# A change to a kernel

A Trainium2 kernel in Tile for eight cores. Each change is traced through the code before it is run; then its result is given, and at the end why.

## The inputs

From the reference program:

~~~python
D_MODEL = 1024
BATCH = 1
SEQ = 256
DEPTH = 2
HEAD_DIM = 64
ATT_WIDTH = D_MODEL // 2
ATT_HEADS = ATT_WIDTH // HEAD_DIM
SG_WIDTH = D_MODEL // 4
SG_GROUPS = 4
SG_GROUP_DIM = SG_WIDTH // SG_GROUPS
CONV_WIDTH = D_MODEL // 4
MIX_WIDTH = ATT_WIDTH + SG_WIDTH + CONV_WIDTH
Q_OFF = 0
K_OFF = Q_OFF + ATT_WIDTH
V_OFF = K_OFF + ATT_WIDTH
SGU_OFF = V_OFF + ATT_WIDTH
SGV_OFF = SGU_OFF + SG_WIDTH
CA_OFF = SGV_OFF + SG_WIDTH
CG_OFF = CA_OFF + CONV_WIDTH
IN_COLS = CG_OFF + CONV_WIDTH
MOBA_BLOCK = 256
MOBA_TOPK = 3
Q_CHUNK = 128
SG_CHUNK = 128
CONV_TAPS = 31
ROPE_THETA = 10000.0
N_EXPERTS = 16
N_EXPERT_GROUPS = 4
EXPERTS_PER_GROUP = N_EXPERTS // N_EXPERT_GROUPS
TOP_K = 2
D_EXPERT = D_MODEL // 2
LN_EPS = 1e-5
NEG = -1e30
DEEPNORM_ALPHA = (2.0 * DEPTH) ** 0.25
DEEPNORM_BETA = (8.0 * DEPTH) ** -0.25
kernel_name = "hymba_moba_gmlp_conformer_grouped_moe"
_drawn_inputs = setup_float32
def setup_float32(seed: int = 0) -> dict:
    key = jax.random.key(0)
    ks = jax.random.split(key, 24)
    f32 = jnp.float32
    nrm = lambda k, shape, sc: jax.random.normal(k, shape, f32) * sc
    gain = lambda k, shape: 1.0 + 0.02 * jax.random.normal(k, shape, f32)
    return {
        "x": jax.random.normal(ks[0], (BATCH, SEQ, D_MODEL), f32),
        "ln_in_g": gain(ks[1], (D_MODEL,)),
        "ln_in_b": nrm(ks[2], (D_MODEL,), 0.02),
        "w_in": nrm(ks[3], (DEPTH, D_MODEL, IN_COLS), D_MODEL ** -0.5),
        "w_out": nrm(ks[4], (DEPTH, MIX_WIDTH, D_MODEL), MIX_WIDTH ** -0.5 * DEEPNORM_BETA),
        "sg_ln_g": gain(ks[5], (DEPTH, SG_WIDTH)),
        "sg_ln_b": nrm(ks[6], (DEPTH, SG_WIDTH), 0.02),
        "sg_w": nrm(ks[7], (DEPTH, SG_GROUPS, SG_CHUNK, SG_CHUNK), SG_CHUNK ** -0.5),
        "sg_b": gain(ks[8], (DEPTH, SG_GROUPS, SG_CHUNK)),
        "conv_w": nrm(ks[9], (DEPTH, CONV_TAPS, CONV_WIDTH), CONV_TAPS ** -0.5),
        "conv_b": nrm(ks[10], (DEPTH, CONV_WIDTH), 0.02),
        "conv_ln_g": gain(ks[11], (DEPTH, CONV_WIDTH)),
        "conv_ln_b": nrm(ks[12], (DEPTH, CONV_WIDTH), 0.02),
        "ln_mix_g": gain(ks[13], (DEPTH, D_MODEL)),
        "ln_mix_b": nrm(ks[14], (DEPTH, D_MODEL), 0.02),
        "w_router": nrm(ks[15], (D_MODEL, N_EXPERTS), D_MODEL ** -0.5),
        "router_bias": nrm(ks[16], (N_EXPERTS,), 0.01),
        "w_gate": nrm(ks[17], (DEPTH, N_EXPERTS, D_MODEL, D_EXPERT), D_MODEL ** -0.5),
        "w_up": nrm(ks[18], (DEPTH, N_EXPERTS, D_MODEL, D_EXPERT), D_MODEL ** -0.5),
        "w_down": nrm(ks[19], (DEPTH, N_EXPERTS, D_EXPERT, D_MODEL), D_EXPERT ** -0.5 * DEEPNORM_BETA),
        "ln_ffn_g": gain(ks[20], (DEPTH, D_MODEL)),
        "ln_ffn_b": nrm(ks[21], (DEPTH, D_MODEL), 0.02),
    }
def setup_float32(seed=0):
    import zlib
    import numpy as np
    out = dict(_drawn_inputs(seed))
    spreads = {}
    factors = {'sg_ln_g': 14.596,
     'sg_ln_b': 17.202,
     'sg_b': 4.627,
     'conv_b': 3.012,
     'conv_ln_g': 4.413,
     'conv_ln_b': 8.0}
    for name, (base, spread) in spreads.items():
        noise = np.random.default_rng([zlib.crc32(name.encode()), seed]).standard_normal(out[name].shape)
        drawn = base * np.exp(spread * noise) if base else spread * noise
        out[name] = __import__('jax').numpy.asarray(drawn.astype(out[name].dtype))
    for name, factor in factors.items():
        out[name] = (out[name] * factor).astype(out[name].dtype)
    return out
def setup_inputs():
    return {k: jnp.asarray(v).astype(jnp.bfloat16) for k, v in setup_float32(0).items()}
~~~

## The kernel

This version passes the check below. Parts that the changes do not touch are left out, as marked.

~~~python
import numpy as np
import ml_dtypes
from concourse import mybir
import concourse.bass as bass
BF = mybir.dt.bfloat16
F32 = mybir.dt.float32
I32 = mybir.dt.int32
ALU = mybir.AluOpType
ACTF = mybir.ActivationFunctionType
AX = mybir.AxisListType
GROUPS = [list(range(8))]
ALL = ("core_a", "core_b", "hbm")
ALPHA = float((2.0 * 2) ** 0.25)
EPS = 1e-5
C_GELU = 0.7978845608028654
def input_shard_spec():
    return {
        "x": (None, ALL, None),
        "sg_w": (None, None, ("core_b", "hbm"), None),
        "sg_b": (None, None, ("core_b", "hbm")),
        "w_gate": (None, ALL, None, None),
        "w_up": (None, ALL, None, None),
        "w_down": (None, ALL, None, None),
    }
def _consts():
# ... lines 26 to 29 left out
    iota = np.tile(np.arange(1, 129, dtype=np.float32)[None, :], (128, 1))
    cmask = np.where(q[None, :] <= q[:, None], 0.0, -1e30).astype(np.float32)
    cb = np.concatenate([cmask, tri, iota], axis=1).astype(bf)
    inv = 10000.0 ** (-np.arange(32, dtype=np.float32) / 32)
    ang = np.arange(256, dtype=np.float32)[:, None] * inv[None, :]
# ... lines 35 to 37 left out
    s64 = np.concatenate([-sin, sin], 0)
    rope = np.concatenate(
        [np.concatenate([c64 * 0.125, c64], 0), np.concatenate([s64 * 0.125, s64], 0)], axis=1
    ).astype(np.float32)
    pid, t, hf, c, r, p = np.ogrid[:8, :32, :2, :2, :4, :16]
    m = (c == pid // 4) & (32 * r + 16 * hf + p <= 32 * (pid % 4) + t)
    return ident.astype(bf), cb, rope, m.reshape(256, 256).astype(np.float32).astype(bf)
def kernel(tc, ins, outs):
    nc = tc.nc
    id_np, cb_np, rope_np, tril_np = _consts()
    id_d = nc.inline_tensor(id_np, name="k_id")
    cb_d = nc.inline_tensor(cb_np, name="k_cb")
    rope_d = nc.inline_tensor(rope_np, name="k_rope")
    tril_d = nc.inline_tensor(tril_np, name="k_tril")
    pid = nc.partition_id()
# ... lines 53 to 59 left out
    ):
        V, S, G, T = nc.vector, nc.scalar, nc.gpsimd, nc.tensor
        def ps(shape, dt=F32):
            return pp.tile(shape, dt, name="ps", tag="ps")
        DEP = mybir.DependencyInfo(mybir.DependencyClass.Sync, mybir.DependencyReason.DATA)
        def load(out, in_, after=None):
            d = nc.sync.dma_start(out=out, in_=in_)
            if after is not None:
                tc.add_manual_dep(d.ins, after.ins.name, DEP, reason="load behind send")
            return d
        x_sb = ap.tile([32, 1024], BF, name="x_sb", tag="htm")
        load(x_sb[:], ins["x"][0])
        ident_ = cp.tile([128, 128], BF, name="ident")
        ident = ident_[:]
        load(ident, id_d[:, :])
        fill = cp.tile([128, 512], BF, name="fill")
        o1024, o256, ones = (fill[:, i * 128 : (i + 1) * 128] for i in range(3))
# ... lines 77 to 79 left out
        cb = cp.tile([128, 384], BF, name="cb")
        cmask, tri, iota = (cb[:, i * 128 : (i + 1) * 128] for i in range(3))
        pa0 = cp.tile([16, 128], BF, name="pa0")
        pb = cp.tile([124, 128], BF, name="pb")
        locs = {}
        def load_loc(l, parts, after=None):
            if l not in locs:
                locs[l] = wp.tile([128, 8, 1024], BF, name=f"loc{l}", tag="loc")
            w = ins["w_in"][l].rearrange("(k p) c -> p k c", p=128)
            for i in parts:
                load(locs[l][:, :, i * 256 : (i + 1) * 256], w[:, :, 1536 + i * 256 : 1792 + i * 256], after)
        qkvs = {}
        def load_qkv(l, parts, after=None):
            if l not in qkvs:
                qkvs[l] = tuple(wp.tile([128, 8, 2, 64], BF, name=f"{n}{l}", tag=n) for n in ("qk", "qs", "wv"))
            qk, qs, v = qkvs[l]
            w = ins["w_in"][l].rearrange("(k p) c -> p k c", p=128)
            for i in parts:
                load((qk[:, :, 0, :], qk[:, :, 1, :], v[:, :, 0, :])[i], w[:, :, bass.ds(pid * 64 + i * 512, 64)], after)
        def arrange_qkv(qkv, copy):
            qk, qs, v = qkv
            copy(qs[:, :, :, 0:32], qk[:, :, :, 32:64])
            copy(qs[:, :, :, 32:64], qk[:, :, :, 0:32])
            copy(v[:, :, 1, :], v[:, :, 0, :])
        wos = {}
        def load_out(l, parts, after=None):
            if l not in wos:
                wos[l] = wp.tile([128, 8, 1024], BF, name=f"wo{l}", tag="wo")
            w = ins["w_out"][l].rearrange("(k p) c -> p k c", p=128)
            for k, n in parts:
                load(wos[l][:, k : k + n, :], w[:, k : k + n, :], after)
        moe = {}
        def load_exp(l, nm, e, after=None, parts=((0, 4), (4, 4))):
            key = {"g": "w_gate", "u": "w_up", "d": "w_down"}[nm]
            shp = [128, 4, 1024] if nm == "d" else [128, 8, 512]
            if (l, nm, e) not in moe:
                moe[(l, nm, e)] = wp.tile(shp, BF, name=f"w{nm}{l}{e}", tag=f"wd{e}" if nm == "d" else f"w{nm}{l}{e}")
            w = moe[(l, nm, e)]
            src = ins[key][l, e].rearrange("(k p) f -> p k f", p=128)
            for b, n in parts:
                if nm == "d":
                    load(w[:, :, b * 128 : (b + n) * 128], src[:, :, b * 128 : (b + n) * 128], after)
                else:
                    load(w[:, b : b + n, :], src[:, b : b + n, :], after)
        load_loc(0, (2,))
        load(pa0[0:8, :], ins["ln_in_g"][:].rearrange("(r c) -> r c", c=128))
        load(pa0[8:16, :], ins["ln_in_b"][:].rearrange("(r c) -> r c", c=128))
        load(pb[:], ins["conv_w"][:, :, :].flatten().rearrange("(r c) -> r c", c=128))
        load_loc(0, (3,))
        paA = cp.tile([20, 128], BF, name="paA")
        paC = cp.tile([64, 128], BF, name="paC")
        rw = cp.tile([1, 272], BF, name="rw")
        wr_b = cp.tile([128, 8, 16], BF, name="wr_b")
        sgw = ap.tile([32, 2, 4, 128], BF, name="sgw", tag="fr1")
        tril = cp.tile([32, 256], BF, name="tril")
        rope = cp.tile([128, 2, 256], F32, name="rope")
        off = {}
        r = 0
        for n in ("sg_ln_g", "sg_ln_b", "conv_ln_g", "conv_ln_b", "conv_b", "ln_mix_g", "ln_mix_b", "ln_ffn_g", "ln_ffn_b"):
            off[n] = r
            r += 16 if n.startswith("ln") else 4
        nrow = r
        def load_rows(names, tr):
            for n in names:
                m = 16 if n.startswith("ln") else 4
                o = off[n]
                t_, o = (paA, o) if o < 20 else (paC, o - 20)
                dst = t_[o : o + m, :]
                load(dst, ins[n][:, :].flatten().rearrange("(r c) -> r c", c=128), tr)
        load_rows(("sg_ln_g", "sg_ln_b", "conv_ln_g", "conv_ln_b", "conv_b"), None)
        load(tril[:], tril_d[bass.ds(pid * 32, 32), :])
        epst = cp.tile([128, 2], F32, name="epst")
        G.memset(epst[:, 0:1], EPS)
        G.memset(epst[:, 1:2], 4 * EPS)
        S.preload_act_table_set("natural_log_exp_and_others")
        def bcast(apx, n):
            return apx.unsqueeze(1).to_broadcast([128, n, apx.shape[-1]])
        class Norm:
            def __init__(self, z, n, ones_ap, gb, nm, eps=0):
                self.z, self.n, self.o, self.nm, self.eps = z, n, ones_ap, nm, eps
                self.g, self.b = (a.unsqueeze(2).to_broadcast([128, n, 32]) for a in gb)
            def squares(self, a=slice(None)):
                if a.start in (None, 0):
                    self.zz = tp.tile([128, self.n, 2, 32], BF, name=f"zz{self.nm}")
                V.tensor_copy(self.zz[:, a, 0, :], self.z[:, a])
                if self.eps:
                    V.tensor_tensor(self.zz[:, a, 1, :], self.z[:, a], self.z[:, a], op=ALU.mult)
                else:
                    S.activation(self.zz[:, a, 1, :], self.z[:, a], ACTF.Square)
            def sums(self):
                self.st = ps([128, 64])
                for k in range(self.n):
                    T.matmul(self.st[:], self.o, self.zz[:, k].rearrange("p a t -> p (a t)"), start=(k == 0), stop=(k == self.n - 1))
            def var_sq(self):
                self.var = tp.tile([128, 32], F32, name=f"var{self.nm}")
                S.activation(self.var[:], self.st[:, 0:32], ACTF.Square)
            def var_sub(self):
                V.tensor_tensor(self.var[:], self.st[:, 32:64], self.var[:], op=ALU.subtract)
            def var_pow(self):
                S.activation(self.var[:], self.var[:], ACTF.Ln, bias=epst[:, self.eps : self.eps + 1])
                S.activation(self.var[:], self.var[:], ACTF.Exp, scale=-0.5)
            def rstd(self):
                self.var_sq()
                self.var_sub()
                self.var_pow()
            def center(self):
                self.d = tp.tile([128, self.n, 32], F32, name=f"d{self.nm}")
                V.tensor_tensor(self.d[:], self.z, bcast(self.st[:, 0:32], self.n), op=ALU.subtract)
                V.tensor_tensor(self.d[:], self.d[:], self.g, op=ALU.mult)
            def scale(self):
                return V.tensor_tensor(self.d[:], self.d[:], bcast(self.var[:], self.n), op=ALU.mult)
            def shift(self, out, eng=None):
                return (eng or V).tensor_tensor(out, self.d[:], self.b, op=ALU.add)
        def open_coll(stream, *dsts):
            ctx = tc.collective(replica_groups=GROUPS, shared_outs=[d[:] for d in dsts], sems=len(dsts), stream=stream)
            return ctx, ctx.__enter__(), dsts
        def send(opened, *pairs, **kw):
            ctx, cc, dsts = opened
            incs = [cc.remote_dma_broadcast_einops(d, s_, remote_sem=sem, **kw) for sem, (d, s_) in zip(cc.sems, pairs)]
            for sem, inc, dst in zip(cc.sems, incs, dsts):
                cc.wait_inc(sem, inc, acquire=[dst[:]])
            last = cc.last_trigger
            ctx.__exit__(None, None, None)
            return last
        def warm(n):
            w = ps([128, 512])
            for _ in range(n):
                T.matmul(w[:], ident, fill[:], start=True, stop=True)
        def split(dst_hi, dst_lo, src):
            V.tensor_copy(dst_hi, src)
            return V.tensor_tensor(dst_lo, src, dst_hi, op=ALU.subtract)
        cwT = cp.tile([128, 124], F32, name="cwT")
        def taps(l, h):
            return cwT[:, l * 62 : (l + 1) * 62].rearrange("p (j h) -> p h j", h=2)[:, h]
        def diag_pool(dg, l, h, begin, end):
            for j in range(begin, end, 4):
                m = min(4, end - j)
                G.tensor_tensor(
                    dg[:, h, j : j + m, :],
                    ident.unsqueeze(1).to_broadcast([128, m, 128]),
                    taps(l, h)[:, j : j + m].unsqueeze(2).to_broadcast([128, m, 128]),
                    op=ALU.mult,
                )
        def diag_dve(dg, l, h, begin):
            for j in range(begin, 31):
                V.tensor_scalar(dg[:, h, j, :], ident, taps(l, h)[:, j : j + 1], None, op0=ALU.mult)
        diag = wp.tile([128, 2, 31, 128], BF, name="dg0", tag="dg")
        Hp = cp.tile([128, 8, 8, 32], BF, name="Hp")
        opened = open_coll("Hp", Hp)
        pidw = cp.tile([1, 1], BF, name="pidw")
        V.tensor_copy(pidw[:], ident_[0:1, bass.ds(pid, 1)])
        pT0 = cp.tile([128, 16], F32, name="pT0")
# ... lines 232 to 234 left out
        h_own = ap.tile([128, 8, 32], F32, name="h_own0", tag="h_own")
        hb = ap.tile([128, 8, 32], BF, name="hb0", tag="hb")
        xz = ap.tile([128, 8, 32], F32, name="xz", tag="z")
        V.tensor_copy(xz[:], tx[:])
        ln = Norm(xz[:], 8, o1024, (pT0[:, 0:8], pT0[:, 8:16]), "8")
        ln.squares()
        ln.sums()
        ln.rstd()
        t = ps([128, 16], BF)
        T.transpose(t[:], pa0[:], ident[0:16, 0:16])
        V.tensor_copy(pT0[:], t[:])
        ln.center()
        t = ps([128, 124], BF)
        T.transpose(t[:], pb[:], ident[0:124, 0:124])
        V.tensor_scalar(cwT[:], t[:], 0.5, None, op0=ALU.mult)
        diag_pool(diag, 0, 0, 0, 8)
        warm(4)
        ln.scale()
        gate = ln.shift(hb[:])
        ln.shift(h_own[:])
        S.preload_act_table_set("exp_and_others")
        pT = cp.tile([128, 84], F32, name="pT")
        wrg = cp.tile([128, 2, 8, 16], F32, name="wrg")
        gwb = cp.tile([32, 2, 2, 16], F32, name="gwb")
        rbias = cp.tile([32, 16], F32, name="rbias")
        wsT = cp.tile([128, 2, 4, 2, 32], BF, name="wsT")
        nident = cp.tile([32, 32], F32, name="nident")
        def prm(name, l, n=8):
            return pT[:, off[name] + n * l : off[name] + n * l + n]
        def prepare_rows(pa, o, n):
            t = ps([128, 64], BF)
            T.transpose(t[:, 0:n], pa[:], ident[0:n, 0:n])
            V.tensor_copy(pT[:, o : o + n], t[:, 0:n])
        sgm = [ap.tile([32, 4, 256], BF, name=f"sgm{l}", tag=f"fs{l}") for l in range(2)]
        def prepare_mixer():
            sgv = sgw[:].rearrange("t l g (r h p) -> t (l g) h r p", h=2, p=16)
            for l in range(2):
                for h in range(2):
                    for c in range(2):
                        o = h * 128 + c * 64
                        G.tensor_tensor(
                            sgm[l][:, :, o : o + 64].rearrange("t a (r p) -> t a r p", p=16),
                            sgv[:, 4 * l : 4 * l + 4, h],
                            tril[:, o : o + 64].rearrange("t (r p) -> t r p", p=16).unsqueeze(1).to_broadcast([32, 4, 4, 16]),
                            op=ALU.mult,
                        )
        def mixer_rows(l):
            t = ps([128, 8, 32], BF)
            for a in range(4):
                for h in range(2):
                    T.transpose(t[:, a * 2 + h, :], sgm[l][:, a, h * 128 : (h + 1) * 128], ident[0:32, 0:32])
            S.activation(wsT[:, l], t[:].rearrange("p (g h) t -> p g h t", g=4), ACTF.Copy)
        onef = cp.tile([128, 32], F32, name="onef")
        wrx = cp.tile([128, 2, 8, 16], F32, name="wrx")
        def prepare_router(l):
            for w, nm in ((wrg, "ln_mix_g"), (wrx, "ln_mix_b")):
                G.tensor_tensor(w[:, l], wr_b[:], prm(nm, l).unsqueeze(2).to_broadcast([128, 8, 16]), op=ALU.mult)
        def router_rows(l):
            t = ps([32, 2, 8, 16])
            for i, w in enumerate((wrg, wrx)):
                T.matmul(t[:, i].rearrange("t k e -> t (k e)"), onef[:], w[:, l].rearrange("p k e -> p (k e)"), start=True, stop=True)
            if l == 0:
                t2 = ps([32, 16])
                T.matmul(t2[:], ones[0:1, 0:32], rw[:, 0:16], start=True, stop=True)
            def finish():
                V.tensor_reduce(gwb[:, l], t[:].rearrange("t a k e -> t a e k"), axis=AX.X, op=ALU.add)
                if l == 0:
                    V.tensor_copy(rbias[:], t2[:])
            return finish
        gr = cp.tile([128, 9, 2, 2, 32], BF, name="gr")
        def gather_h(opened, hb):
            return send(opened, (Hp[:].rearrange("p r k t -> p r (k t)"), hb[:].rearrange("p k t -> p (k t)")), repeat="R p f -> S p R f")
        for l in range(2):
            gather_h(opened, hb)
            if l == 0:
                load_qkv(0, (0, 1), gate)
                load_loc(0, (1,), gate)
                load_qkv(0, (2,), gate)
            else:
                load_loc(1, (0,), gate)
                load_exp(1, "g", 0, gate, ((0, 2),))
                arrange_qkv(qkvs[1], G.tensor_copy)
            qk, qs, wv = qkvs[l]
            loc = locs[l]
            hl = ap.tile([128, 8, 2, 32], BF, name="hl", tag="hl")
            S.activation(hl[:, :, 0, :], h_own[:], ACTF.Copy)
            V.tensor_tensor(hl[:, :, 1, :], h_own[:], hb[:], op=ALU.subtract)
            if l == 0:
                G.memset(gr[:, 0], 0.0)
                diag_pool(diag, 0, 0, 8, 24)
                for j in range(12):
                    S.activation(diag[:, 1, j, :], ident, ACTF.Copy, scale=taps(0, 1)[:, j : j + 1])
                diag_dve(diag, 0, 1, 15)
            uu = ap.tile([128, 2, 32], F32, name="uu", tag="uu")
            gsu = ap.tile([128, 2, 32], F32, name="gsu", tag="gsu")
            def gate_u(eng, src):
                eng.tensor_copy(uu[:], src[:, :, 1, :])
                eng.tensor_tensor(uu[:], uu[:], src[:, :, 0, :], op=ALU.add)
                eng.tensor_tensor(gsu[:], uu[:], uu[:], op=ALU.mult)
                yield
                gelu_poly(gsu, uu, eng)
                eng.tensor_scalar(gsu[:], gsu[:], -50.0, None, op0=ALU.max)
                yield
            def gate_u_exp():
                S.activation(gsu[:], gsu[:], ACTF.Exp, scale=-2.0 * C_GELU)
                yield
                S.activation(gsu[:], gsu[:], ACTF.Ln, bias=1.0)
                yield
                S.activation(gsu[:], gsu[:], ACTF.Exp, scale=-1.0)
                yield
            def own_cols(base, n):
                p = ps([128, n, 2, 32])
                for m in range(n):
                    for k in range(8):
                        T.matmul(p[:, m].rearrange("p a t -> p (a t)"), loc[:, k, base + m * 128 : base + (m + 1) * 128], hl[:, k].rearrange("p a t -> p (a t)"), start=(k == 0), stop=(k == 7))
                return p
            def join(nm, p, n):
                o = ap.tile([128, n, 32], F32, name=nm, tag=nm)
                V.tensor_copy(o[:], p[:, :, 1, :])
                V.tensor_tensor(o[:], o[:], p[:, :, 0, :], op=ALU.add)
                return o
            def gelu_poly(o, x, eng=V):
                eng.tensor_scalar(o[:], o[:], 0.044715, 1.0, op0=ALU.mult, op1=ALU.add)
                eng.tensor_tensor(o[:], o[:], x[:], op=ALU.mult)
            pga = own_cols(512, 4)
            if l == 0:
                warm(6)
            pvv = own_cols(256, 2)
            ga_ = join("ga_", pga, 4)
            tg = ap.tile([128, 2, 32], F32, name="tg", tag="tg")
            S.activation(tg[:], ga_[:, 2:4, :], ACTF.Tanh, scale=0.5)
            glu = ap.tile([128, 2, 32], F32, name="glu", tag="glu")
            V.scalar_tensor_tensor(glu[:], tg[:], 1.0, ga_[:, 0:2, :], op0=ALU.add, op1=ALU.mult)
            gs_ = ap.tile([128, 2, 2, 32], BF, name="gs_", tag="gs_")
            gate = split(gs_[:, :, 0, :], gs_[:, :, 1, :], glu[:])
            opened = open_coll("gr", gr)
            send(opened, (gr[:, 1:9].rearrange("p r a b t -> p r (a b t)"), gs_[:].rearrange("p a b t -> p (a b t)")), repeat="R p f -> S p R f")
            vv = join("vv", pvv, 2)
            gsv = ap.tile([128, 2, 32], F32, name="gsv", tag="gsv")
            S.activation(gsv[:], vv[:], ACTF.Square)
            if l == 0:
                load(rope[:], rope_d[:, :].rearrange("p (a t) -> p a t", a=2), gate)
                load(cb[:], cb_d[:, :], gate)
                load(sgw[:], ins["sg_w"][:, :, :, :].rearrange("l g t s -> t l g s"), gate)
                load_loc(0, (0,), gate)
                load_out(0, ((4, 2), (6, 2)), gate)
                load(rw[:, 16:272], ins["sg_b"][:, :, :].flatten().unsqueeze(0), gate)
                load(wr_b[:], ins["w_router"][:, :].rearrange("(k p) e -> p k e", p=128), gate)
                load_out(0, ((0, 1),), gate)
                load_rows(("ln_mix_g", "ln_mix_b", "ln_ffn_g", "ln_ffn_b"), gate)
                load(rw[:, 0:16], ins["router_bias"][:].unsqueeze(0), gate)
            else:
                load_out(1, ((0, 2), (2, 2), (4, 2), (7, 1)), gate)
            va = ap.tile([128, 2, 2, 256], BF, name="va", tag="fr0")
            opened = open_coll("va", va)
            gw = ap.tile([128, 2, 2, 64], BF, name="gw", tag="gw")
            if l == 0:
                diag_pool(diag, 0, 0, 24, 31)
            G.tensor_copy(gw[:, :, :, 32:64], gs_[:])
            if l == 0:
                diag_pool(diag, 0, 1, 12, 15)
                G.memset(onef[:], 1.0)
                G.tensor_scalar(nident[:], ident[0:32, 0:32], -1.0, None, op0=ALU.mult)
                prepare_mixer()
                arrange_qkv(qkvs[0], V.tensor_copy)
            gelu_poly(gsv, vv)
            S.activation(gsv[:], gsv[:], ACTF.Tanh, scale=C_GELU)
            S.preload_act_table_set("natural_log_exp_and_others")
            pqk = [ps([128, 256]) for _ in range(2)]
            for s_, w_ in ((0, qk), (1, qs)):
                for k in range(8):
                    T.matmul(pqk[s_][:], w_[:, k].rearrange("p a c -> p (a c)"), Hp[:, :, k, :], start=(k == 0), stop=(k == 7))
            gv = ap.tile([128, 2, 32], F32, name="gv", tag="gv")
            V.scalar_tensor_tensor(gv[:], gsv[:], 1.0, vv[:], op0=ALU.add, op1=ALU.mult)
            lnv = Norm(gv[:], 2, o256, (prm("sg_ln_g", l, 2), prm("sg_ln_b", l, 2)), "v", eps=1)
            lnv.squares()
            if l == 0:
                prepare_rows(paA, 0, 20)
            pv = ps([128, 256])
            for k in range(8):
                T.matmul(pv[:], wv[:, k].rearrange("p a c -> p (a c)"), Hp[:, :, k, :], start=(k == 0), stop=(k == 7))
            lnv.sums()
            lnv.var_sq()
            vT = ap.tile([128, 256], BF, name="vT", tag="vT")
            S.activation(vT[:], pv[:], ACTF.Copy)
            rt = ap.tile([128, 2, 256], F32, name="rt", tag="rt")
            for s_ in range(2):
                V.tensor_tensor(rt[:, s_, :], pqk[s_][:], rope[:, s_, :], op=ALU.mult)
            V.tensor_copy(gw[:, :, :, 0:32], gr[:, bass.ds(pid, 1)].rearrange("p o a b t -> p (o a) b t"))
            lnv.var_sub()
            lnv.var_pow()
            qT = ap.tile([64, 256], BF, name="qT", tag="qT")
            kT = ap.tile([64, 256], BF, name="kT", tag="kT")
            V.tensor_tensor(qT[:], rt[0:64, 0, :], rt[0:64, 1, :], op=ALU.add)
            V.tensor_tensor(kT[:], rt[64:128, 0, :], rt[64:128, 1, :], op=ALU.add)
            if l == 1:
                puu = own_cols(0, 2)
                pus = ap.tile([128, 2, 2, 32], F32, name="pus", tag="pus")
                S.activation(pus[:], puu[:], ACTF.Copy)
                for _ in gate_u(G, pus):
                    pass
            lnv.center()
            lnv.scale()
            cv = ps([128, 2, 2, 32])
            def conv(h, begin=0, end=31):
                for j in range(begin, end):
                    T.matmul(cv[:, h], diag[:, h, j, :], gw[:, h, :, 2 + j : 34 + j], start=(j == 0), stop=(j == 30))
            if l == 1:
                conv(0)
            sc = ps([128, 384])
            T.matmul(sc[:, 0:128], ident, cmask, start=True, stop=False)
            T.matmul(sc[:, 0:128], qT[:, 0:128], kT[:, 0:128], start=False, stop=True)
            T.matmul(sc[:, 256:384], ident, cmask, start=True, stop=False)
            T.matmul(sc[:, 256:384], qT[:, 128:256], kT[:, 128:256], start=False, stop=True)
            T.matmul(sc[:, 128:256], qT[:, 128:256], kT[:, 0:128], start=True, stop=True)
            conv(1 if l == 1 else 0)
            vn = ap.tile([128, 2, 32], F32, name="vn", tag="vn")
            lnv.shift(vn[:])
            vhl = ap.tile([128, 2, 2, 32], BF, name="vhl", tag="vhl")
            split(vhl[:, 0], vhl[:, 1], vn[:])
            nm = tp.tile([128, 2], F32, name="nm")
            V.tensor_reduce(nm[:, 0:1], sc[:, 0:128], axis=AX.X, op=ALU.max, negate=True)
            V.tensor_reduce(nm[:, 1:2], sc[:, 128:384], axis=AX.X, op=ALU.max, negate=True)
            P = ap.tile([128, 384], BF, name="P", tag="P")
            sm = tp.tile([128, 2], F32, name="sm")
# ... lines 460 to 462 left out
            for a in range(2):
                T.transpose(pvt[:, a, :], vT[:, a * 128 : (a + 1) * 128], ident)
            vtp = ps([32, 2, 256], BF)
            for a in range(2):
                for h in range(2):
                    T.transpose(vtp[:, a, h * 128 : (h + 1) * 128], vhl[:, a, h, :], ident)
            def conv_norm():
                zc = ap.tile([128, 2, 32], F32, name="zc", tag="zc")
                V.tensor_tensor(zc[:], cv[:, :, 0, :], prm("conv_b", l, 2).unsqueeze(2).to_broadcast([128, 2, 32]), op=ALU.add)
                V.tensor_tensor(zc[:], cv[:, :, 1, :], zc[:], op=ALU.add)
                lnc = Norm(zc[:], 2, o256, (prm("conv_ln_g", l, 2), prm("conv_ln_b", l, 2)), "c")
                lnc.squares()
                return lnc
            gexp = gate_u_exp()
            vd = ap.tile([128, 2, 128], BF, name="vd", tag="vd")
            if l == 1:
                next(gexp)
                lnc = conv_norm()
                lnc.sums()
                next(gexp)
            vh = ap.tile([32, 2, 256], BF, name="vh", tag="vh")
            gate = V.tensor_copy(vh[:], vtp[:])
            rc = tp.tile([128, 2], F32, name="rc")
# ... lines 486 to 489 left out
            yr = ap.tile([128, 8, 32], BF, name="yr", tag="yr")
            opened = open_coll("yr", yr)
            if l == 0:
                load_out(0, ((1, 1), (2, 2)), gate)
            else:
                load_exp(1, "g", 0, gate, ((2, 4),))
            if l == 1:
                lnc.var_sq()
                next(gexp)
                S.activation(vd[:], pvt[:], ACTF.Copy)
                lnc.var_sub()
                lnc.var_pow()
            else:
                S.activation(vd[:], pvt[:], ACTF.Copy)
                mixer_rows(0)
                conv(1)
            ptp = ps([128, 384], BF)
            for i in range(3):
                T.transpose(ptp[:, i * 128 : (i + 1) * 128], P[:, i * 128 : (i + 1) * 128], ident)
            if l == 0:
                puu = own_cols(0, 2)
                lnc = conv_norm()
                lnc.sums()
            PT = ap.tile([128, 384], BF, name="PT", tag="PT")
            V.tensor_copy(PT[:], ptp[:])
            yp = ps([128, 256])
            T.matmul(yp[:, 0:128], vd[:, 0, :], PT[:, 0:128], start=True, stop=True)
            T.matmul(yp[:, 128:256], vd[:, 0, :], PT[:, 128:256], start=True, stop=False)
# ... lines 518 to 522 left out
            ya = ap.tile([128, 8, 32], BF, name="ya", tag="ya")
# ... lines 524 to 528 left out
            Ht = ap.tile([128, 2, 1024], BF, name="Ht", tag="Ht")
            Hg = ap.tile([128, 2, 16], BF, name="Hg", tag="Hg")
            opened = open_coll("Ht", Ht, Hg)
            if l == 1:
                G.tensor_tensor(gsu[:], gsu[:], uu[:], op=ALU.mult)
            load_exp(l, "g", 0, gate, ((6, 2),) if l else ((0, 4), (4, 4)))
            load_exp(l, "u", 0, gate)
            load_exp(l, "g", 1, gate)
            load_exp(l, "u", 1, gate, ((0, 4), (4, 2)) if l else ((0, 4),))
            lnc.center()
            if l == 0:
                next(gup)
# ... lines 541 to 544 left out
            for g in range(4):
                for i in range(4):
                    T.matmul(pmo[g], va[:, i // 2, i % 2, g * 64 : (g + 1) * 64], wsT[:, l, g, i // 2, :], start=False, stop=(i == 3), skip_group_check=True)
            warm(2)
            yh = ap.tile([128, 4, 2, 32], BF, name="yh", tag="yh")
            ysf = ap.tile([128, 2, 32], F32, name="ysf", tag="ysf")
            lnc.scale()
            hc = ap.tile([128, 2, 32], F32, name="hc", tag="hc")
            lnc.shift(hc[:])
            th = ap.tile([128, 2, 32], F32, name="th", tag="th")
            S.activation(th[:], hc[:], ACTF.Exp, scale=-1.0)
            if l == 0:
# ... lines 557 to 561 left out
                diag = wp.tile([128, 2, 31, 128], BF, name="dg1", tag="dg")
                diag_pool(diag, 1, 0, 0, 12)
            V.tensor_scalar(th[:], th[:], 1.0, None, op0=ALU.add)
            V.reciprocal(th[:], th[:])
            V.tensor_tensor(th[:], th[:], hc[:], op=ALU.mult)
# ... lines 567 to 572 left out
            yt = ap.tile([128, 4, 32], BF, name="yt", tag="yt")
# ... lines 574 to 587 left out
            z = ap.tile([128, 8, 32], F32, name="z", tag="z")
            V.scalar_tensor_tensor(z[:], h_own[:], ALPHA, mx[:, :, 0, :], op0=ALU.mult, op1=ALU.add)
            V.tensor_tensor(z[:], z[:], mx[:, :, 1, :], op=ALU.add)
            h_mid = ap.tile([128, 8, 32], F32, name="h_mid", tag="h_mid")
            hmb = ap.tile([128, 8, 32], BF, name="hmb", tag="hb")
# ... lines 593 to 596 left out
            if l == 0:
                router_pe()
            ln.sums()
            pr = ps([32, 16])
            for k in range(8):
                T.matmul(pr[:], z[:, k, :], wrg[:, l, k, :], start=(k == 0), stop=(k == 7))
            junk = tp.tile([32, 32], F32, name="junk")
            mt = tp.tile([32, 2], F32, name="mt")
            lg = tp.tile([32, 16], F32, name="lg")
            ln.rstd()
            V.scalar_tensor_tensor(junk[:], ln.st[0:32, 0:32], 1.0, ident[0:32, 0:32], op0=ALU.mult, op1=ALU.mult, accum_out=mt[:, 0:1])
            ln.center()
            V.scalar_tensor_tensor(lg[:], gwb[:, l, 0, :], mt[:, 0:1], pr[:], op0=ALU.mult, op1=ALU.subtract)
            V.scalar_tensor_tensor(junk[:], ln.var[0:32, :], 1.0, nident[:], op0=ALU.mult, op1=ALU.mult, accum_out=mt[:, 1:2])
            htm = ap.tile([32, 1024], BF, name="htm", tag="htm")
            htg = ap.tile([32, 16], BF, name="htg", tag="htg")
            def half(h, eng):
                a = slice(4 * h, 4 * h + 4)
                eng.tensor_tensor(ln.d[:, a], ln.d[:, a], bcast(ln.var[:], 4), op=ALU.mult)
                yield
                eng.tensor_tensor(hmb[:, a], ln.d[:, a], ln.b[:, a], op=ALU.add)
                t_ = ps([32, 512], BF)
                for k in range(4):
                    T.transpose(t_[:, k * 128 : (k + 1) * 128], hmb[:, 4 * h + k, :], ident)
                S.activation(htm[:, 512 * h : 512 * h + 512], t_[:], ACTF.Copy)
                yield
            h0, h1 = half(0, V), half(1, G)
            next(h0)
            V.scalar_tensor_tensor(lg[:], lg[:], mt[:, 1:2], gwb[:, l, 1, :], op0=ALU.mult, op1=ALU.add)
            sg = tp.tile([32, 16], F32, name="sg")
            bi = tp.tile([32, 16], F32, name="bi")
            S.activation(sg[:], lg[:], ACTF.Exp, scale=-1.0)
            next(h0)
            V.tensor_scalar(sg[:], sg[:], 1.0, None, op0=ALU.add)
            next(h1)
            V.reciprocal(sg[:], sg[:])
            next(h1)
            if l == 0:
                router_pe = router_rows(1)
            warm(8 if l else 6)
            S.preload_act_table_set("exp_and_others")
            V.tensor_tensor(bi[:], sg[:], rbias[:], op=ALU.add)
            b4 = bi[:].rearrange("p (g e) -> p g e", e=4)
            pr6 = tp.tile([32, 4, 6], F32, name="pr6")
            b22 = bi[:].rearrange("p (g a b) -> p g a b", a=2, b=2)
            V.tensor_tensor(pr6[:, :, 0:2], b4[:, :, 0:2], b4[:, :, 2:4], op=ALU.add)
            V.tensor_tensor(pr6[:, :, 2:4], b22[:, :, :, 0], b22[:, :, :, 1], op=ALU.add)
            V.tensor_tensor(pr6[:, :, 4:5], b4[:, :, 0:1], b4[:, :, 3:4], op=ALU.add)
            V.tensor_tensor(pr6[:, :, 5:6], b4[:, :, 1:2], b4[:, :, 2:3], op=ALU.add)
            gs = tp.tile([32, 4], F32, name="gs")
            V.tensor_reduce(gs[:], pr6[:], axis=AX.X, op=ALU.max)
            gm = tp.tile([32, 1], F32, name="gm")
            V.tensor_reduce(gm[:], gs[:], axis=AX.X, op=ALU.max)
            pen = tp.tile([32, 4], F32, name="pen")
            V.tensor_scalar(pen[:], gs[:], gm[:], -1e9, op0=ALU.is_lt, op1=ALU.mult)
            mb = tp.tile([32, 16], F32, name="mb")
            V.tensor_tensor(mb[:].rearrange("p (g e) -> p g e", e=4), b4, pen[:].unsqueeze(2).to_broadcast([32, 4, 4]), op=ALU.add)
            m8 = tp.tile([32, 8], F32, name="m8")
            V.max(out=m8[:], in_=mb[:])
            ga = tp.tile([32, 16], F32, name="ga")
            gsum = tp.tile([32, 1], F32, name="gsum")
# ... lines 658 to 661 left out
            fr = [ap.tile([128, 8, 128], BF, name=f"fr{h}", tag=f"fr{h}") for h in range(2)]
            opened = open_coll("fr", *fr)
            load_exp(l, "u", 1, gate, ((6, 2),) if l else ((4, 4),))
            for i in range(2):
                for e in range(2):
                    load_exp(l, "d", e, gate, ((4 * i, 4),))
            if l == 0:
                load_loc(1, (2, 3), gate)
                load_qkv(1, (0,), gate)
            ln.shift(h_mid[:])
            if l == 0:
                router_pe()
            if l == 0:
                mixer_rows(1)
                diag_pool(diag, 1, 0, 12, 31)
                diag_pool(diag, 1, 1, 0, 31)
            gall = Hg[:, :, bass.ds(pid * 2, 2)]
            mk = tp.tile([128, 2, 2], BF, name="mk")
            V.tensor_scalar(mk[:], gall, 0.0, None, op0=ALU.not_equal)
            gsel = tp.tile([128, 2, 2], F32, name="gsel")
# ... lines 682 to 685 left out
            pos = tp.tile([128, 4], F32, name="pos")
            V.scalar_tensor_tensor(pos[:], pp_[:].rearrange("p c e -> p (c e)"), 1.0, mk[:].rearrange("p c e -> p (c e)"), op0=ALU.add, op1=ALU.mult)
            pcnt = ps([1, 2])
            T.matmul(pcnt[:], ones[:, 0:1], mk[:, 0, :], start=True, stop=False)
            T.matmul(pcnt[:], ones[:, 0:1], mk[:, 1, :], start=False, stop=True)
            warm(1)
            cnt = tp.tile([1, 1], I32, name="cnt")
            def gather(p):
                ps_ = pos
                if p:
                    ps_ = tp.tile([128, 4], F32, name="posp")
                    V.tensor_scalar(ps_[:], pos[:], -64.0 * p, None, op0=ALU.add)
                Sl = ap.tile([128, 2, 2, 64], BF, name="Sl", tag=f"Sl{min(p, 1)}")
                V.tensor_tensor(
# ... lines 700 to 706 left out
                X = ap.tile([128, 8, 128], BF, name="X", tag=f"X{min(p, 1)}")
                for q in range(4):
# ... lines 709 to 712 left out
                    if q % 2 == 0:
                        V.tensor_copy(X[:, 2 * q : 2 * q + 2, :], pX[:])
                    else:
                        S.activation(X[:, 2 * q : 2 * q + 2, :], pX[:], ACTF.Copy)
                return Sl, X
            fs = [ap.tile([128, 8, 4, 32], BF, name=f"fs{h}", tag=f"fs{h}") for h in range(2)]
            po = [None] * 4
            def expert_pass(p, gathered, last):
                Sl, X = gathered
                acts = ap.tile([128, 2, 4, 64], BF, name="acts", tag="acts")
                Sg = ap.tile([128, 2, 2, 64], BF, name="Sg", tag="Sg")
# ... lines 724 to 729 left out
                for e in range(2):
                    pg, pu = (ps([128, 4, 64]) for _ in range(2))
                    for q_, w_ in ((pg, moe[(l, "g", e)]), (pu, moe[(l, "u", e)])):
                        for k in range(8):
                            for m in range(4):
                                T.matmul(q_[:, m, :], w_[:, k, m * 128 : (m + 1) * 128], X[:, k, e * 64 : (e + 1) * 64], start=(k == 0 and m == 0), stop=(k == 7), skip_group_check=True)
                    tt = tp.tile([128, 4, 64], F32, name="tt")
                    S.activation(tt[:], pg[:], ACTF.Tanh, scale=0.5)
                    V.scalar_tensor_tensor(tt[:], tt[:], 1.0, pg[:], op0=ALU.add, op1=ALU.mult)
                    V.tensor_tensor(acts[:, e], tt[:], pu[:], op=ALU.mult)
                if last:
                    S.preload_act_table_set("natural_log_exp_and_others")
                SgT = ap.tile([128, 256], BF, name="SgT", tag="SgT")
# ... lines 743 to 746 left out
                Y = ap.tile([128, 1024], BF, name="Y", tag="rt")
                for n in range(4):
# ... lines 749 to 753 left out
                    if n % 2 == 0:
                        V.tensor_copy(o, pY[:])
                    else:
                        S.activation(o, pY[:], ACTF.Copy)
                for j in range(4):
# ... lines 759 to 764 left out
            ET = mybir.EngineType
            moe_engines = (ET.PE, ET.Activation, ET.DVE)
            nmax = nc.values_load(cnt[0:1, 0:1], engines=moe_engines, min_val=0, max_val=256)
            def experts(npass):
                for p in range(npass):
                    expert_pass(p, gather(p) if p else first, p == npass - 1)
                for j in range(4):
                    src = po[j][:].rearrange("p d (s t) -> p s d t", s=8)
                    o = fs[j // 2][:, :, 2 * (j % 2) : 2 * (j % 2) + 2, :]
                    if j % 2 == 0:
                        V.tensor_copy(o, src)
                    else:
                        S.activation(o, src, ACTF.Copy)
# ... lines 778 to 790 left out
            z2 = ap.tile([128, 8, 32], F32, name="z2", tag="z")
            h_own = ap.tile([128, 8, 32], F32, name="h_own", tag="h_own")
            hb = ap.tile([128, 8, 32], BF, name="hb", tag="hb")
# ... lines 794 to 797 left out
            fsum = tp.tile([128, 4, 32], F32, name="fsum")
# ... lines 799 to 813 left out
        for h in range(2):
# ... lines 815 to 817 left out
            ots.append(ap.tile([32, 512], BF, name=f"ot{h}", tag=f"ot{h}"))
# ... lines 819 to 824 left out
            ogs.append(wp.tile([32, 8, 512], BF, name=f"og{h}", tag=("wo", "loc")[h]))
# ... lines 826 to 832 left out
~~~

## The check

Each version is built for the chip and then run in the instruction-level simulator with its race detector on. The run must end, and the outputs must be finite and agree with the reference within bounds. A version can fail by a data race, a semaphore race, a deadlock, NaN or inf, wrong values, a read of memory that it has not written, or a refusal by the build. The simulator fills memory that was never written with NaN and refuses most reads of bytes that still belong to an earlier tile. Tile gives a tile its slot at its first write; tiles of one tag take their slots in the order in which the code first writes them, while other ready work may be reordered; a deadlock over slots is found when the kernel is built.

## Change 1, to the kernel above

~~~diff
--- before.py
+++ after.py
@@ -100,6 +100,8 @@
             qk, qs, v = qkv
             copy(qs[:, :, :, 0:32], qk[:, :, :, 32:64])
             copy(qs[:, :, :, 32:64], qk[:, :, :, 0:32])
+        def double_v(qkv, copy):
+            qk, qs, v = qkv
             copy(v[:, :, 1, :], v[:, :, 0, :])
         wos = {}
         def load_out(l, parts, after=None):
@@ -126,6 +128,7 @@
         load(pa0[8:16, :], ins["ln_in_b"][:].rearrange("(r c) -> r c", c=128))
         load(pb[:], ins["conv_w"][:, :, :].flatten().rearrange("(r c) -> r c", c=128))
         load_loc(0, (3,))
+        load_qkv(0, (0, 1))
         paA = cp.tile([20, 128], BF, name="paA")
         paC = cp.tile([64, 128], BF, name="paC")
         rw = cp.tile([1, 272], BF, name="rw")
@@ -307,13 +310,16 @@
         for l in range(2):
             gather_h(opened, hb)
             if l == 0:
-                load_qkv(0, (0, 1), gate)
                 load_loc(0, (1,), gate)
+                load(rope[:], rope_d[:, :].rearrange("p (a t) -> p a t", a=2), gate)
                 load_qkv(0, (2,), gate)
+                load(cb[:], cb_d[:, :], gate)
+                load(sgw[:], ins["sg_w"][:, :, :, :].rearrange("l g t s -> t l g s"), gate)
             else:
                 load_loc(1, (0,), gate)
                 load_exp(1, "g", 0, gate, ((0, 2),))
                 arrange_qkv(qkvs[1], G.tensor_copy)
+                double_v(qkvs[1], G.tensor_copy)
             qk, qs, wv = qkvs[l]
             loc = locs[l]
             hl = ap.tile([128, 8, 2, 32], BF, name="hl", tag="hl")
@@ -322,9 +328,10 @@
             if l == 0:
                 G.memset(gr[:, 0], 0.0)
                 diag_pool(diag, 0, 0, 8, 24)
-                for j in range(12):
+                for j in range(9):
                     S.activation(diag[:, 1, j, :], ident, ACTF.Copy, scale=taps(0, 1)[:, j : j + 1])
-                diag_dve(diag, 0, 1, 15)
+                diag_dve(diag, 0, 1, 19)
+                arrange_qkv(qkvs[0], V.tensor_copy)
             uu = ap.tile([128, 2, 32], F32, name="uu", tag="uu")
             gsu = ap.tile([128, 2, 32], F32, name="gsu", tag="gsu")
             def gate_u(eng, src):
@@ -357,9 +364,25 @@
                 eng.tensor_scalar(o[:], o[:], 0.044715, 1.0, op0=ALU.mult, op1=ALU.add)
                 eng.tensor_tensor(o[:], o[:], x[:], op=ALU.mult)
             pga = own_cols(512, 4)
-            if l == 0:
-                warm(6)
+            pqk = [ps([128, 256]) for _ in range(2)]
+            def proj_qk(s_):
+                w_ = (qk, qs)[s_]
+                for k in range(8):
+                    T.matmul(pqk[s_][:], w_[:, k].rearrange("p a c -> p (a c)"), Hp[:, :, k, :], start=(k == 0), stop=(k == 7))
+            if l == 0:
+                proj_qk(0)
             pvv = own_cols(256, 2)
+            if l == 1:
+                proj_qk(0)
+            proj_qk(1)
+            rt = ap.tile([128, 2, 256], F32, name="rt", tag="rt")
+            def rotate(s_):
+                V.tensor_tensor(rt[:, s_, :], pqk[s_][:], rope[:, s_, :], op=ALU.mult)
+            qT = ap.tile([64, 256], BF, name="qT", tag="qT")
+            kT = ap.tile([64, 256], BF, name="kT", tag="kT")
+            def add_qk():
+                V.tensor_tensor(qT[:], rt[0:64, 0, :], rt[0:64, 1, :], op=ALU.add)
+                V.tensor_tensor(kT[:], rt[64:128, 0, :], rt[64:128, 1, :], op=ALU.add)
             ga_ = join("ga_", pga, 4)
             tg = ap.tile([128, 2, 32], F32, name="tg", tag="tg")
             S.activation(tg[:], ga_[:, 2:4, :], ACTF.Tanh, scale=0.5)
@@ -369,13 +392,12 @@
             gate = split(gs_[:, :, 0, :], gs_[:, :, 1, :], glu[:])
             opened = open_coll("gr", gr)
             send(opened, (gr[:, 1:9].rearrange("p r a b t -> p r (a b t)"), gs_[:].rearrange("p a b t -> p (a b t)")), repeat="R p f -> S p R f")
+            if l == 0:
+                rotate(0)
             vv = join("vv", pvv, 2)
             gsv = ap.tile([128, 2, 32], F32, name="gsv", tag="gsv")
             S.activation(gsv[:], vv[:], ACTF.Square)
             if l == 0:
-                load(rope[:], rope_d[:, :].rearrange("p (a t) -> p a t", a=2), gate)
-                load(cb[:], cb_d[:, :], gate)
-                load(sgw[:], ins["sg_w"][:, :, :, :].rearrange("l g t s -> t l g s"), gate)
                 load_loc(0, (0,), gate)
                 load_out(0, ((4, 2), (6, 2)), gate)
                 load(rw[:, 16:272], ins["sg_b"][:, :, :].flatten().unsqueeze(0), gate)
@@ -392,18 +414,16 @@
                 diag_pool(diag, 0, 0, 24, 31)
             G.tensor_copy(gw[:, :, :, 32:64], gs_[:])
             if l == 0:
-                diag_pool(diag, 0, 1, 12, 15)
+                diag_pool(diag, 0, 1, 9, 19)
                 G.memset(onef[:], 1.0)
                 G.tensor_scalar(nident[:], ident[0:32, 0:32], -1.0, None, op0=ALU.mult)
                 prepare_mixer()
-                arrange_qkv(qkvs[0], V.tensor_copy)
             gelu_poly(gsv, vv)
             S.activation(gsv[:], gsv[:], ACTF.Tanh, scale=C_GELU)
             S.preload_act_table_set("natural_log_exp_and_others")
-            pqk = [ps([128, 256]) for _ in range(2)]
-            for s_, w_ in ((0, qk), (1, qs)):
-                for k in range(8):
-                    T.matmul(pqk[s_][:], w_[:, k].rearrange("p a c -> p (a c)"), Hp[:, :, k, :], start=(k == 0), stop=(k == 7))
+            rotate(1 if l == 0 else 0)
+            if l == 0:
+                double_v(qkvs[0], V.tensor_copy)
             gv = ap.tile([128, 2, 32], F32, name="gv", tag="gv")
             V.scalar_tensor_tensor(gv[:], gsv[:], 1.0, vv[:], op0=ALU.add, op1=ALU.mult)
             lnv = Norm(gv[:], 2, o256, (prm("sg_ln_g", l, 2), prm("sg_ln_b", l, 2)), "v", eps=1)
@@ -411,29 +431,31 @@
             if l == 0:
                 prepare_rows(paA, 0, 20)
             pv = ps([128, 256])
+            if l == 0:
+                lnv.sums()
             for k in range(8):
                 T.matmul(pv[:], wv[:, k].rearrange("p a c -> p (a c)"), Hp[:, :, k, :], start=(k == 0), stop=(k == 7))
-            lnv.sums()
+            if l == 1:
+                lnv.sums()
             lnv.var_sq()
             vT = ap.tile([128, 256], BF, name="vT", tag="vT")
             S.activation(vT[:], pv[:], ACTF.Copy)
-            rt = ap.tile([128, 2, 256], F32, name="rt", tag="rt")
-            for s_ in range(2):
-                V.tensor_tensor(rt[:, s_, :], pqk[s_][:], rope[:, s_, :], op=ALU.mult)
+            if l == 0:
+                add_qk()
+            else:
+                rotate(1)
             V.tensor_copy(gw[:, :, :, 0:32], gr[:, bass.ds(pid, 1)].rearrange("p o a b t -> p (o a) b t"))
             lnv.var_sub()
             lnv.var_pow()
-            qT = ap.tile([64, 256], BF, name="qT", tag="qT")
-            kT = ap.tile([64, 256], BF, name="kT", tag="kT")
-            V.tensor_tensor(qT[:], rt[0:64, 0, :], rt[0:64, 1, :], op=ALU.add)
-            V.tensor_tensor(kT[:], rt[64:128, 0, :], rt[64:128, 1, :], op=ALU.add)
+            lnv.center()
+            if l == 1:
+                add_qk()
             if l == 1:
                 puu = own_cols(0, 2)
                 pus = ap.tile([128, 2, 2, 32], F32, name="pus", tag="pus")
                 S.activation(pus[:], puu[:], ACTF.Copy)
                 for _ in gate_u(G, pus):
                     pass
-            lnv.center()
             lnv.scale()
             cv = ps([128, 2, 2, 32])
             def conv(h, begin=0, end=31):
@@ -447,7 +469,8 @@
             T.matmul(sc[:, 256:384], ident, cmask, start=True, stop=False)
             T.matmul(sc[:, 256:384], qT[:, 128:256], kT[:, 128:256], start=False, stop=True)
             T.matmul(sc[:, 128:256], qT[:, 128:256], kT[:, 0:128], start=True, stop=True)
-            conv(1 if l == 1 else 0)
+            if l == 1:
+                conv(1)
             vn = ap.tile([128, 2, 32], F32, name="vn", tag="vn")
             lnv.shift(vn[:])
             vhl = ap.tile([128, 2, 2, 32], BF, name="vhl", tag="vhl")
@@ -466,6 +489,8 @@
             for a in range(2):
                 for h in range(2):
                     T.transpose(vtp[:, a, h * 128 : (h + 1) * 128], vhl[:, a, h, :], ident)
+            if l == 0:
+                conv(0)
             def conv_norm():
                 zc = ap.tile([128, 2, 32], F32, name="zc", tag="zc")
                 V.tensor_tensor(zc[:], cv[:, :, 0, :], prm("conv_b", l, 2).unsqueeze(2).to_broadcast([128, 2, 32]), op=ALU.add)
@@ -501,13 +526,13 @@
                 lnc.var_pow()
             else:
                 S.activation(vd[:], pvt[:], ACTF.Copy)
-                mixer_rows(0)
                 conv(1)
             ptp = ps([128, 384], BF)
             for i in range(3):
                 T.transpose(ptp[:, i * 128 : (i + 1) * 128], P[:, i * 128 : (i + 1) * 128], ident)
             if l == 0:
                 puu = own_cols(0, 2)
+                mixer_rows(0)
                 lnc = conv_norm()
                 lnc.sums()
             PT = ap.tile([128, 384], BF, name="PT", tag="PT")
~~~

### Trace

1. The hunks, in order.
- `arrange_qkv` loses the copy into `v[:, :, 1, :]`, which becomes `double_v`.
- `load_qkv(0, (0, 1))` moves up to the opening loads, without a gate.
- At l=0, `rope`, `cb` and `sgw` (tag `fr1`) load ahead of the `gr` send. At l=1 `double_v` runs on G.
- Layer 0's diagonals for h=1: S takes 0..8, V starts at 19, and `arrange_qkv` follows on V.
- `warm(6)` goes. `pqk`, `rt`, `qT` and `kT` are declared early, and `proj_qk` runs around `pvv`.
- `rotate(0)` runs after the `gr` send at l=0. The old load lines go.
- G takes diagonals 9..18, and the old `arrange_qkv` goes.
- `rotate(1)` (l=0) or `rotate(0)` (l=1) follows the Tanh, with `double_v` at l=0.
- `lnv.sums` precedes the `pv` matmuls at l=0. `add_qk`, `rotate(1)` and `lnv.center` are reordered.
- At l=0 `conv(0)` moves behind the `vtp` transposes, and `mixer_rows(0)` behind `puu`.

2. Does every byte of `qk`, `qs` and `wv` have a writer before its first read? For l=0, `load_qkv(0, (0, 1))` fills `qk[:, :, 0, :]` and `qk[:, :, 1, :]`. V's `arrange_qkv` then fills columns 0:32 and 32:64 of `qs` for both halves, from `qk`. `proj_qk(0)` reads `qk` and `proj_qk(1)` reads `qs`, both later in the code. Part 2 fills `v[:, :, 0, :]`, and `double_v(qkvs[0], V.tensor_copy)` fills `v[:, :, 1, :]` ahead of the `pv` loop. For l=1 both helpers run on G at the layer's head, the same three copies as before. The split leaves no gap.

3. Is the ungated early load legal in its place? `load_qkv` needs `pid`, `qkvs` and `wp`, all defined above it. Later, `load_qkv(0, (2,), gate)` finds `qkvs[0]` and adds part 2 only. The layer-1 tiles of the same tags are first loaded behind the expert loads, so first-write order stays layer 0, then layer 1.

4. Are all 31 diagonals written once for h=1? S: `range(9)` gives 0..8. G: `diag_pool(diag, 0, 1, 9, 19)` gives j=9 (9..12), j=13 (13..16), j=17 with m=min(4, 2)=2 (17, 18). V: 19..30. The sum is 9 + 10 + 12 = 31 with no overlap. For h=0, 0..7, 8..23 and 24..30 are unchanged. All sources are SBUF, so G touches no PSUM.

5. Do `rope`, `cb` and `sgw` arrive before use? The `gate` they carry is the `ln.shift(hb[:])` instruction, an earlier V instruction with no dependency on these loads. `rotate(0)` reads `rope` afterwards, `cmask` is read at `sc`, and `prepare_mixer` reads `sgw` later. `sgw` is the first tile of tag `fr1`; the `fr` tiles are written much later. Each load is a tracked tile write, so its readers wait on its DMA.

6. Can `proj_qk(0)` standing ahead of `pvv` create a cycle, since PE now waits for `Hp` earlier? At l=0 PE runs `pga`, `proj_qk(0)`, `pvv`, `proj_qk(1)`. `Hp` needs `gather_h(opened, hb)` on every core, and `hb` precedes all of this. The `gr` send needs `gs_`, from `ga_`, from `pga`, which stands in front of the wait. V meets `arrange_qkv` first, needing only the ungated DMA, then joins `pga`, splits, and does `rotate(0)`, which waits for PE's first projection and `rope`. The next V item, `join("vv", ...)`, needs `pvv`, which needs `loc` part 1, gated on the old shift. No edge points back. At l=1 `pvv` comes before both projections, and both still follow that layer's `Hp` send.

7. PSUM slots: the buffer count of tag `ps` is in left-out lines; the skill page gives eight banks, so eight is the most a bank-per-tile pool can hold. First writes at l=0: `pga`, `pqk[0]`, `pvv`, `pqk[1]`, the `prepare_rows` tile, `st`, `pv`, `sc`. `pga` is freed by `join("ga_", ...)`, `pqk[0]` by `rotate(0)`, `pvv` by `join("vv", ...)`, `pqk[1]` by `rotate(1)`. All those readers precede, on V, the squares that feed `st`. Four are open together at first; by `st` only the row tile and itself need be open. That the list allocates both `pqk` before `pvv` does not matter, since a slot is given at first write.

8. At l=1: `pga`, `pvv`, `pqk[0]`, `pqk[1]`, `pv`, `st`, `puu`, `cv`, `sc`. V joins the first two, `rotate(0)` frees the third, and `rotate(1)`, after `var_sq`, frees the fourth. `pv` is freed by the `vT` copy, `st` by `center`, and `puu` by the `pus` copy. None of these readers needs a tile that is first written later: `rotate(1)` needs `pqk[1]` only, and `center` needs `st` and the variance chain's predecessors. No slot cycle appears.

9. The later l=0 sequence: `sc`, `pvt`, `vtp`, `cv`, `ptp`, `puu`, the mixer tile, the `lnc` sums. Could eight be exceeded? `sc` ends with its maxima and the left-out softmax reads; `vtp` ends at `vh`, `pvt` at `vd`. Then `cv`, `ptp`, `puu` and the mixer tile remain. The mixer tile is freed by the `wsT` copy on S, `cv` by `conv_norm`, and `ptp` by the `PT` copy, which waits for nothing later on PE. Five with the sums, so room remains on these lines.

10. Does moving `conv(0)` break accumulation in `cv`'s bank? A start clears the bank's bits over the written quadrants, as the Trainium skill's PSUM page states, so two open groups would harm each other. `conv(0)` runs j=0 to 30 completely; `conv(1)` starts later in the same queue, and its start leaves the finished data alone. PSUM writes land in issue order. At l=1 the order is `conv(0)`, then `conv(1)`. `gw[:, :, :, 0:32]` and 32:64 are both written earlier. The two `pqk` tiles have separate slots and complete their groups one at a time.

11. Rotation: `rt[:, 0]` and `rt[:, 1]` must both precede `add_qk`. At l=0 `rotate(0)`, `rotate(1)`, then `add_qk` after the `vT` copy; at l=1 `rotate(0)`, `rotate(1)`, `center`, `add_qk`. Each rotation has one PSUM input, within VectorE's limit. `rt` shares its tag with `Y`: layer 0 writes `rt`, then `Y`, then layer 1 writes `rt`; the early declaration leaves that order intact.

12. `wsT[:, 0]` is now written after `puu`, yet its printed reader, the `pmo` loop, stands well below. `sgm[0]` has tag `fs0`; its last read still precedes the `fs` tiles. `lnv.sums` ahead of `pv` needs only `zz`; `center`'s parameters come from `prepare_rows(paA, 0, 20)` above. At l=1 `center` now precedes the `puu` work, which shares no operand with it.

13. No fault survives. The riskiest new access is `proj_qk(0)` reading `Hp` ahead of `pvv`; `cc.wait_inc(sem, inc, acquire=[dst[:]])` orders the arrival, and `pga` before it keeps the next send independent. A residual risk lies in the unseen pool size and the left-out softmax lines. The forecast is that the version passes.

Verdict before the run: it passes the check (chance of passing: 88 in 100).

### Result

The version passed the check.

## Why change 1 passed

A near version read memory that it had not written, or went out of bounds:

~~~text
concourse.bass_interp.WorkerFailure: Worker process crashed during simulation: 1 (exit code 1), 2 (exit code 1), 3 (exit code 1), 4 (exit code 1), 5 (exit code 1), 6 (exit code 1), 7 (exit code 1), 8 (exit code 1)
Worker 1 raised RuntimeError: Attempt to read data for sbuf tensor wv0_137 (id: 15) accessed memory that's partially uninitialized
(The other workers' errors are in this exception's `raised`, and on stderr.)
~~~

From that version to this one:

~~~diff
--- before.py
+++ after.py
@@ -423,4 +423,6 @@
             S.preload_act_table_set("natural_log_exp_and_others")
             rotate(1 if l == 0 else 0)
+            if l == 0:
+                double_v(qkvs[0], V.tensor_copy)
             gv = ap.tile([128, 2, 32], F32, name="gv", tag="gv")
             V.scalar_tensor_tensor(gv[:], gsv[:], 1.0, vv[:], op0=ALU.add, op1=ALU.mult)
@@ -441,5 +443,4 @@
             if l == 0:
                 add_qk()
-                double_v(qkvs[0], V.tensor_copy)
             else:
                 rotate(1)
~~~

The easiest place to break was the second half of `wv`. Splitting `arrange_qkv` took the copy `copy(v[:, :, 1, :], v[:, :, 0, :])` into `double_v`, so its place in the code had to be chosen anew. The reader is the `pv` loop, where `wv[:, k].rearrange("p a c -> p (a c)")` takes both halves. The load fills only `v[:, :, 0, :]`.

Here `double_v(qkvs[0], V.tensor_copy)` stands after `rotate(1 if l == 0 else 0)`, ahead of that loop. Tile therefore records the matmuls as readers of the copy and makes them wait. For layer 1 the call on `G` stands at the head of the layer.

In the near version the only layer-0 call stood after `add_qk()`, which comes behind the `pv` loop. The matmuls were then traced with no earlier write of the second half, so nothing made them wait for it; the copy became a later write that follows the read. The message names `wv0` as "partially uninitialized", which fits a half-filled tile; it names no instruction, but the `pv` loop is the only printed reader of `wv` between the two places of the call. The deciding rule comes from the code's order together with Tile's tracking of reads after writes; here the check refuses the read of memory never written.

On a chip. No chip run of this version is shown, and a pass in the simulator leaves that open.

The trace in hindsight. The forecast was right. Step 2 decided it: it placed `double_v(qkvs[0], V.tensor_copy)` "ahead of the `pv` loop", which is exactly where the near version differed. Two steps overstate. Step 8: "`rotate(1)` needs `pqk[1]` only"; it also reads `rope`. Step 12: `lnv.sums` "needs only `zz`"; its matmul also reads `self.o`, here `o256`. Neither changes the result, as both are prepared earlier. Step 13 ranked the `Hp` read as riskiest, while the near run failed on `wv0`. Steps 7 and 9 rested on left-out lines for the `ps` pool size, and step 9 for the softmax reads; the pass settles those doubts for the build and the simulator.

To carry over. When a helper that prepares several tiles is split and a copy moves, check for each layer that the moved copy still stands in the code before the first matmul that reads the whole tile.
